# A change to a kernel

A Trainium2 kernel in Tile. Each change is traced through the code before it is run; then its result is given, and at the end why.

## The inputs

From the reference program:

~~~python
D_MODEL = 1024
BATCH = 1
SEQ = 512
DEPTH = 1
HEAD_DIM = 64
FOX_HEADS = 4
FOX_W = FOX_HEADS * HEAD_DIM
CONV_W = 256
CONV_K = 3
MLSTM_HEADS = 4
MLSTM_W = MLSTM_HEADS * HEAD_DIM
MLSTM_CHUNK = 64
SWA_Q_HEADS = 8
SWA_KV_HEADS = 2
SWA_W = SWA_Q_HEADS * HEAD_DIM
SWA_KV_W = SWA_KV_HEADS * HEAD_DIM
WINDOW = 128
Q_BLOCK = 128
REL_BUCKETS = 32
REL_MAX_DIST = 128
N_BRANCH = 4
D_FF = -(-8 * D_MODEL // (3 * 256)) * 256
EPS = 1e-6
SPLIT_SIZES = (FOX_W, FOX_W, FOX_W, FOX_HEADS,
               CONV_W, CONV_W, CONV_W,
               MLSTM_W, MLSTM_W, MLSTM_W, MLSTM_HEADS, MLSTM_HEADS, MLSTM_W,
               SWA_W, SWA_KV_W, SWA_KV_W,
               N_BRANCH * D_MODEL)
IN_COLS = sum(SPLIT_SIZES)
kernel_name = 'hybrid_fox_conv_mlstm_swa_block'
_drawn_inputs = setup_inputs
def setup_inputs(seed: int = 0) -> dict:
    key = jax.random.key(seed)
    ks = jax.random.split(key, 24)
    def nrm(k, shape, scale):
        return jax.random.normal(k, shape, jnp.float32) * scale
    return {
        'x': nrm(ks[0], (BATCH, SEQ, D_MODEL), 1.0),
        'rel_bias': nrm(ks[1], (REL_BUCKETS, SWA_Q_HEADS), 0.5),
        'attn_norm': 1.0 + nrm(ks[2], (DEPTH, D_MODEL), 0.05),
        'w_in': nrm(ks[3], (DEPTH, D_MODEL, IN_COLS), D_MODEL ** -0.5),
        'fox_f_bias': 3.0 + nrm(ks[4], (DEPTH, FOX_HEADS), 1.0),
        'fox_q_gain': 1.0 + nrm(ks[5], (DEPTH, HEAD_DIM), 0.05),
        'fox_k_gain': 1.0 + nrm(ks[6], (DEPTH, HEAD_DIM), 0.05),
        'conv_w': nrm(ks[7], (DEPTH, CONV_K, CONV_W), CONV_K ** -0.5),
        'mlstm_i_bias': nrm(ks[8], (DEPTH, MLSTM_HEADS), 0.1),
        'mlstm_f_bias': 4.0 + nrm(ks[9], (DEPTH, MLSTM_HEADS), 1.0),
        'mlstm_h_gain': 1.0 + nrm(ks[10], (DEPTH, MLSTM_W), 0.05),
        'swa_q_gain': 1.0 + nrm(ks[11], (DEPTH, HEAD_DIM), 0.05),
        'swa_k_gain': 1.0 + nrm(ks[12], (DEPTH, HEAD_DIM), 0.05),
        'swa_sinks': nrm(ks[13], (DEPTH, SWA_Q_HEADS), 1.0),
        'w_fox_out': nrm(ks[14], (DEPTH, FOX_W, D_MODEL), FOX_W ** -0.5),
        'w_conv_out': nrm(ks[15], (DEPTH, CONV_W, D_MODEL), CONV_W ** -0.5),
        'w_mlstm_out': nrm(ks[16], (DEPTH, MLSTM_W, D_MODEL), MLSTM_W ** -0.5),
        'w_swa_out': nrm(ks[17], (DEPTH, SWA_W, D_MODEL), SWA_W ** -0.5),
        'w_merge_out': nrm(ks[18], (DEPTH, D_MODEL, D_MODEL), D_MODEL ** -0.5),
        'ffn_norm': 1.0 + nrm(ks[19], (DEPTH, D_MODEL), 0.05),
        'w_gate': nrm(ks[20], (DEPTH, D_MODEL, D_FF), D_MODEL ** -0.5),
        'w_up': nrm(ks[21], (DEPTH, D_MODEL, D_FF), D_MODEL ** -0.5),
        'w_down': nrm(ks[22], (DEPTH, D_FF, D_MODEL), D_FF ** -0.5),
    }
def setup_inputs(seed=0):
    import zlib
    import numpy as np
    out = dict(_drawn_inputs(seed))
    spreads = {}
    factors = {'fox_q_gain': 7.141,
     'fox_k_gain': 7.031,
     'mlstm_i_bias': 64.0,
     'mlstm_h_gain': 4.112,
     'swa_q_gain': 8.0,
     'swa_k_gain': 8.0,
     'swa_sinks': 200.0,
     'rel_bias': 3.178}
    for name, (base, spread) in spreads.items():
        noise = np.random.default_rng([zlib.crc32(name.encode()), seed]).standard_normal(out[name].shape)
        drawn = base * np.exp(spread * noise) if base else spread * noise
        out[name] = __import__('jax').numpy.asarray(drawn.astype(out[name].dtype))
    for name, factor in factors.items():
        out[name] = (out[name] * factor).astype(out[name].dtype)
    return out
~~~

## The kernel

This version passes the check below. Parts that the changes do not touch are left out, as marked.

~~~python
from contextlib import ExitStack
import concourse.bass as bass
import concourse.tile as tile
from concourse import mybir
from concourse.masks import make_identity
from concourse._compat import with_exitstack
F32 = mybir.dt.float32
F32R = mybir.dt.float32r
BF16 = mybir.dt.bfloat16
AF = mybir.ActivationFunctionType
ALU = mybir.AluOpType
PSUM = bass.MemoryType.PSUM
DRAM = bass.MemoryType.DRAM
P = 128
D = 1024
NT = 512
NB = NT // P
KO = D // P
HD = 64
DFF = 2816
FB = DFF // P
EPS = 1e-6
NEG = -1.0e30
BIG = 3.0e38
LW = 384
FOX_H, ML_H, SWA_H, SWA_KV = 4, 4, 8, 2
NV = 396
C_AN, C_FN, C_FQ, C_FK, C_SQ, C_SK, C_HG, C_CW, C_GB = 0, 8, 16, 17, 18, 19, 20, 22, 28
N_COL = 29
TUNE = {
    "n_s": 58, "n_wk": 11, "w_raw": 4, "w_buf": 4, "w_ahead": 4, "mm": 4,
    "norm_lag": 18, "fox_p": 6, "fox_t": 4, "fox_v": 6, "swa_p": 10, "swa_t": 3, "swa_v": 5, "swa_d": 0,
    "ml_p": 4, "ml_v": 3, "ml_n": 8, "warm": 7, "xn_0": 3, "xn_p": 3,
}
@with_exitstack
def kernel_body(
    ctx: ExitStack,
    tc: tile.TileContext,
    xT: bass.AP,
    cols: bass.AP,
    sinks: bass.AP,
    rel_bias: bass.AP,
    onehot: bass.AP,
    w_tok: bass.AP,
    w_str: bass.AP,
    outT: bass.AP,
):
    nc = tc.nc
    const = ctx.enter_context(tc.tile_pool(name="const", bufs=1))
    big = ctx.enter_context(tc.tile_pool(name="big", bufs=1))
    psum = ctx.enter_context(tc.tile_pool(name="psum", bufs=1, space=PSUM))
    dram = ctx.enter_context(tc.tile_pool(name="dram", bufs=1, space=DRAM))
    N_S, N_WK = TUNE["n_s"], TUNE["n_wk"]
    W_RAW, W_BUF, W_AHEAD = TUNE["w_raw"], TUNE["w_buf"], TUNE["w_ahead"]
    def s_tile(name, dt=F32):
        return big.tile([P, NT], dt, tag="s", name=name, bufs=N_S)
    def wk(name, dt=F32):
        return big.tile([P, NT], dt, tag="wk", name=name, bufs=N_WK)
    def ps_mm(name):
        return psum.tile([P, NT], F32, tag="mm", name=name, bufs=TUNE["mm"])
    def ps_at(name):
        return psum.tile([P, NT], F32, tag="at", name=name, bufs=8 - TUNE["mm"])
    def small(name, n):
        return big.tile([P, n], F32, tag=f"sm{n}", name=name, bufs=4)
    nc.scalar.preload_act_table_set("natural_log_exp_and_others")
    col = const.tile([P, N_COL], F32, name="col")
    xc, wr = [], []
    for ko in range(KO):
        xc.append(wk(f"xc{ko}"))
        nc.sync.dma_start(xc[ko], xT[ko * P:(ko + 1) * P, :])
        if ko % 2 == 0:
            wr.append(big.tile([P, 2 * NV], F32, tag="wraw", name=f"wnr{ko}", bufs=W_RAW))
# ... lines 73 to 78 left out
    ident = const.tile([P, P], F32, name="ident")
    make_identity(nc, ident)
    ident_bf = const.tile([P, P], BF16, name="ident_bf")
    nc.gpsimd.tensor_copy(ident_bf, ident)
    ones = const.tile([P, 2], F32, name="ones")
    nc.gpsimd.memset(ones, 1.0)
    ones_r = const.tile([P, P], F32R, name="ones_r")
    nc.gpsimd.memset(ones_r.bitcast(F32), 1.0)
    blk = const.tile([P, P], F32R, name="blk")
# ... lines 88 to 90 left out
    mask_f = const.tile([P, P], F32, name="mask_f")
# ... lines 92 to 96 left out
    mask_bf = const.tile([P, P], BF16, name="mask_bf")
    nc.gpsimd.tensor_copy(mask_bf, mask_f)
    qgain = const.tile([P, 2], F32, name="qgain")
    nc.gpsimd.tensor_scalar(qgain[:, 0:1], col[:, C_FQ:C_FQ + 1], HD ** -0.5, None, op0=ALU.mult)
    nc.gpsimd.tensor_scalar(qgain[:, 1:2], col[:, C_SQ:C_SQ + 1], HD ** -0.5, None, op0=ALU.mult)
    def nc_table(name):
        tc.keep_in_program_order(nc.scalar.preload_act_table_set(name))
    def mm3(out, a, b, start, stop):
        nc.tensor.matmul(out, a[0], b[0], start=start, stop=False)
        nc.tensor.matmul(out, a[0], b[1], start=False, stop=False)
        nc.tensor.matmul(out, a[1], b[0], start=False, stop=stop)
    def split(hi, lo, src):
        nc.scalar.copy(hi, src)
        nc.vector.tensor_tensor(lo, src, hi.bitcast(F32), op=ALU.subtract)
    def scaled_split(hi, lo, src, scale):
        nc.scalar.activation(hi, src, AF.Copy, scale=scale)
        nc.vector.scalar_tensor_tensor(
            lo, src, scale, hi.bitcast(F32), op0=ALU.mult, op1=ALU.subtract)
    def rsqrt(v, out, y0, t):
        nc.scalar.activation(t, v, AF.Ln)
        nc.scalar.activation(y0, t, AF.Exp, scale=-0.5)
        nc.scalar.activation(t, y0, AF.Square)
        nc.vector.scalar_tensor_tensor(t, t, -0.5, v, op0=ALU.mult, op1=ALU.mult)
        nc.vector.scalar_tensor_tensor(out, t, 1.5, y0, op0=ALU.add, op1=ALU.mult)
    n_w = w_str.shape[0]
    stream = {"raw": 0, "split": 0, "raws": [], "ready": []}
    def w_load():
        i = stream["raw"]
        if i < n_w:
            stream["raw"] = i + 1
            raw = big.tile([P, 2 * NT], F32, tag="wraw", name=f"wr{i}", bufs=W_RAW)
            nc.sync.dma_start(raw, w_str[i])
            stream["raws"].append(raw)
    def w_split():
        i = stream["split"]
        if i >= n_w:
            return
        stream["split"] = i + 1
        while stream["raw"] <= min(i + W_RAW - 1, n_w - 1):
            w_load()
        hi = big.tile([P, 2 * NT], F32R, tag="whi", name=f"wh{i}", bufs=W_BUF)
        lo = big.tile([P, 2 * NT], F32R, tag="wlo", name=f"wl{i}", bufs=W_BUF)
        split(hi, lo, stream["raws"][i])
        for h in (slice(0, NT), slice(NT, 2 * NT)):
            stream["ready"].append((hi[:, h], lo[:, h]))
    def w_take():
        while len(stream["ready"]) <= W_AHEAD and stream["split"] < n_w:
            w_split()
        return stream["ready"].pop(0)
    def w_blk(w, j, n=P):
        return w[0][:, j * n:(j + 1) * n], w[1][:, j * n:(j + 1) * n]
    background, deferred = [], []
    pace = {"period": 4, "count": 0}
    def later(steps, fn):
        deferred.append([steps, fn])
    def bg():
        while background:
            try:
                next(background[0])
                return
            except StopIteration:
                background.pop(0)
    def tick():
        for d in deferred:
            d[0] -= 1
        due = [d for d in deferred if d[0] <= 0]
        for d in due:
            deferred.remove(d)
            d[1]()
        pace["count"] += 1
        if pace["count"] >= pace["period"] and not deferred:
            pace["count"] = 0
            bg()
    def flush(keep=0):
        while deferred:
            deferred.pop(0)[1]()
        while len(background) > keep:
            bg()
    warm = const.tile([P, NT], BF16, name="warm")
    nc.vector.memset(warm, 0.0)
    pw = ps_mm("warm_ps")
    for _ in range(TUNE["warm"]):
        nc.tensor.matmul(pw, warm[:, 0:P], warm, start=True, stop=True)
    xg = []
    ssq = wk("ssq")
    ps_n = [ps_at(f"psn{t}") for t in range(NB)]
    for ko in range(KO):
        g = col[:, C_AN + ko:C_AN + ko + 1]
        xh, xl = s_tile(f"xh{ko}", F32R), s_tile(f"xl{ko}", F32R)
        scaled_split(xh, xl, xc[ko], g)
        xg.append((xh, xl))
        half = slice((ko % 2) * NV, (ko % 2) * NV + NV)
        if ko % 2 == 0:
            wnh = big.tile([P, 2 * NV], F32R, tag="whi", name=f"wnh{ko}", bufs=W_BUF)
            wnl = big.tile([P, 2 * NV], F32R, tag="wlo", name=f"wnl{ko}", bufs=W_BUF)
            if ko:
                split(wnh, wnl, wr[ko // 2])
        if ko < 2:
            split(wnh[:, half], wnl[:, half], wr[0][:, half])
        wh, wl = wnh[:, half], wnl[:, half]
        for t in range(NB):
            tb = slice(t * P, (t + 1) * P)
            mm3(ps_n[t][:, 0:NV], (xh[:, tb], xl[:, tb]), (wh, wl), ko == 0, ko == KO - 1)
        if ko == 0:
            nc.scalar.activation(ssq, xc[ko], AF.Square)
        else:
            sq = wk(f"xsq{ko}")
            nc.scalar.activation(sq, xc[ko], AF.Square)
            nc.gpsimd.tensor_tensor(ssq, ssq, sq, op=ALU.add)
    rb_ = s_tile("r_b")
    epsv = s_tile("epsv")
    rcol = const.tile([P, NB], F32, name="rcol")
    def norm_rows(ssq, r_out, epsv_out, tag):
        pv = ps_mm(f"pv_{tag}")
        h, l = wk(f"sh_{tag}", F32R), wk(f"sl_{tag}", F32R)
        nc.vector.tensor_copy(h, ssq)
        nc.vector.tensor_tensor(l, ssq, h.bitcast(F32), op=ALU.subtract)
        nc.tensor.matmul(pv, ones_r, h, start=True, stop=False)
        nc.tensor.matmul(pv, ones_r, l, start=False, stop=True)
        v = wk(f"v_{tag}")
        nc.vector.tensor_scalar(v, pv, 1.0 / D, EPS, op0=ALU.mult, op1=ALU.add)
        if epsv_out is not None:
            nc.vector.tensor_scalar(epsv_out, v, EPS, None, op0=ALU.mult)
        rsqrt(v, r_out, wk(f"y0_{tag}"), wk(f"t_{tag}"))
    pc = ps_mm("pc")
    pcv = pc[:, 0:2 * NB].rearrange("p (t c) -> p t c", c=2)
    for t in range(NB):
        nc.tensor.matmul(pcv[:, t, :], ssq[:, t * P:(t + 1) * P], ones[:, 0:2], start=True, stop=True)
    vc, yc, tcl = small("vc", 4), small("yc", 4), small("tcl", 4)
    nc.vector.tensor_scalar(vc, pcv[:, :, 0], 1.0 / D, EPS, op0=ALU.mult, op1=ALU.add)
    rsqrt(vc, rcol, yc, tcl)
    norm_rows(ssq, rb_, epsv, "a")
    snk = const.tile([P, SWA_H], F32, name="snk")
    nc.sync.dma_start(snk, bass.AP(sinks.tensor, sinks.offset, [[0, P], [1, SWA_H]]))
    rb = const.tile([33, SWA_H], F32, name="rb")
    nc.gpsimd.memset(rb, NEG)
    nc.sync.dma_start(rb[0:32, :], rel_bias)
    oh = const.tile([33, LW], F32, name="oh")
    nc.sync.dma_start(oh, onehot)
    nsnk = const.tile([P, SWA_H], F32, name="nsnk")
    nc.gpsimd.tensor_scalar(nsnk, snk, -1.0, None, op0=ALU.mult)
    vf = [s_tile(f"vf{t}", F32R) for t in range(NB)]
    vs2 = [s_tile(f"vs{i}", F32R) for i in range(2)]
    vs = [vs2[t // 2][:, (t % 2) * 256:(t % 2) * 256 + 256] for t in range(NB)]
    gc = wk("gc")
    nc.gpsimd.memset(gc[:, 0:NB * 96], 0.0)
    gcv = gc[:, 0:NB * 96].rearrange("p (t g) -> p t g", g=96)
    for t in range(NB):
        r1 = rcol[:, t:t + 1]
        for v, c0, n in ((vf[t], 0, FOX_H), (vs[t], 256, SWA_KV)):
            vv = v.rearrange("p (h u d) -> p h u d", h=n, u=2)
            src = ps_n[t][:, c0:c0 + n * HD].rearrange("p (h d) -> p h d", h=n)
            scaled_split(vv[:, :, 0, :], vv[:, :, 1, :], src, r1)
        gdst = gcv[:, t, :].rearrange("p (a b) -> p a b", b=32)[:, :, 0:4]
        nc.vector.tensor_scalar(
            gdst, ps_n[t][:, 384:396].rearrange("p (a b) -> p a b", b=4), r1, None, op0=ALU.mult)
    d_rows = dram.tile([12, NT], F32, name="d_rows")
    acol = const.tile([P, NB, 4], F32, name="acol")
    negc, negm, gexp = [], [], []
    def bcast_row(name, row, part=P):
        t = s_tile(name)
        nc.scalar.dma_start(t, bass.AP(d_rows.tensor, d_rows.offset + row * NT, [[0, P], [1, NT]]))
        return t
    def gate_rows():
        yield
        pg = ps_at("pg")
# ... lines 263 to 273 left out
        on = wk("g_on")
# ... lines 275 to 284 left out
        nc.vector.tensor_copy(ai[32:36], u[64:68])
        nc.vector.tensor_tensor(ai[32:36], ai[32:36], c[32:36], op=ALU.subtract)
        m = wk("g_m")
        nc.vector.tensor_tensor_scan(m[32:36], on[32:36], ai[32:36], 0.0, op0=ALU.mult, op1=ALU.max)
        nc.vector.tensor_tensor(u[32:36], c[32:36], m[32:36], op=ALU.add)
        nc.scalar.activation(u[32:36], u[32:36], AF.Exp, scale=-1.0)
        nc.scalar.dma_start(d_rows[8:12], u[32:36])
        nc.vector.tensor_scalar(m[32:36], m[32:36], -1.0, None, op0=ALU.mult)
        nc.scalar.dma_start(d_rows[4:8], m[32:36])
        yield
        pa = ps_at("pa")
        for t in range(NB):
            nc.tensor.transpose(pa[:, t * 64:(t + 1) * 64], ai[0:64, t * P:(t + 1) * P], ident[0:64, 0:64])
        nc.vector.tensor_copy(acol, pa[:, 0:256].rearrange("p (t c) -> p t c", c=64)[:, :, 32:36])
        yield
    def ml_rows():
        for hh in range(ML_H):
            negm.append(bcast_row(f"negm{hh}", 4 + hh))
        for p in range(2):
            t = s_tile(f"gexp{p}")
            for j in range(2):
                nc.scalar.dma_start(
                    t[j * HD:(j + 1) * HD],
                    bass.AP(d_rows.tensor, d_rows.offset + (8 + 2 * p + j) * NT, [[0, HD], [1, NT]]))
            gexp.append(t)
    d_line = dram.tile([P, SWA_H, LW], F32, name="d_line")
    biasw = []
    def swa_bias_line():
        pl = ps_at("pl")
        nc.tensor.matmul(pl[0:SWA_H, 0:LW], rb, oh, start=True, stop=True)
        ln = wk("ln")
        nc.vector.tensor_copy(ln[0:SWA_H, 0:LW], pl[0:SWA_H, 0:LW])
        src = ln[0:SWA_H, 0:LW]
        src = bass.AP(src.tensor, src.offset, [src.ap[0], [0, P], [1, LW]])
        nc.scalar.dma_start(d_line.rearrange("p h w -> h p w"), src)
        yield
    def swa_bias_load():
        for i in range(4):
            t = s_tile(f"bw{i}")
            nc.scalar.dma_start(
                t.rearrange("p (h k) -> p h k", h=2),
                bass.AP(d_line.tensor, d_line.offset + 127 + 2 * i * LW,
                        [[SWA_H * LW - 1, P], [LW, 2], [1, 256]]))
            biasw.append(t)
    xn = []
    def normed_input(ko):
        t = wk(f"xs{ko}")
        nc.sync.dma_start(t, xT[ko * P:(ko + 1) * P, :])
        nc.gpsimd.tensor_tensor(t, t, rb_, op=ALU.mult)
        h, l = s_tile(f"xnh{ko}", F32R), s_tile(f"xnl{ko}", F32R)
        scaled_split(h, l, t, col[:, C_AN + ko:C_AN + ko + 1])
        xn.append((h, l))
    def proj(name, moving=None):
        ps = ps_mm(name)
        mv = moving or xn
        for ko in range(KO):
            if ko % 4 == 0:
                w = w_take()
            mm3(ps, w_blk(w, ko % 4), mv[ko], ko == 0, ko == KO - 1)
            tick()
        return ps
    def q_stack(name, src, scale=1.0):
        out = []
        for j in range(2):
            own, oth = slice(j * HD, j * HD + HD), slice(HD - j * HD, P - j * HD)
            t = s_tile(f"{name}q{j}", F32R)
            if scale == 1.0:
                split(t[own], t[oth], src[own])
            else:
                scaled_split(t[own], t[oth], src[own], scale)
            out.append(t)
        return out
    def k_stack(name, src):
        out = []
        for j in range(2):
            own, oth = slice(j * HD, j * HD + HD), slice(HD - j * HD, P - j * HD)
            a, b = s_tile(f"{name}a{j}", F32R), s_tile(f"{name}b{j}", F32R)
            nc.scalar.copy(a[own], src[own])
            nc.vector.tensor_copy(a[oth], a.bitcast(F32)[own])
            nc.vector.tensor_tensor(b[own], src[own], a.bitcast(F32)[own], op=ALU.subtract)
            nc.vector.tensor_copy(b[oth], b.bitcast(F32)[own])
            out.append((a, b))
        return out
    def head_normed(name, ps, gain, eps, then):
        qg, sq = s_tile(f"{name}g"), s_tile(f"{name}s")
        nc.scalar.activation(sq, ps, AF.Square)
        nc.scalar.activation(qg, ps, AF.Copy, scale=gain)
        s2 = sum_split(name, sq)
        later(TUNE["norm_lag"], lambda: head_normed_rest(name, qg, sq, s2, eps, then))
    def sum_split(name, sq):
        h, l = s_tile(f"{name}u", F32R), s_tile(f"{name}w", F32R)
        nc.vector.tensor_copy(h, sq)
        nc.gpsimd.tensor_tensor(l, sq, h.bitcast(F32), op=ALU.subtract)
        return h, l
    def head_sums(pm, s2):
        nc.tensor.matmul(pm, blk, s2[0], start=True, stop=False)
        nc.tensor.matmul(pm, blk, s2[1], start=False, stop=True)
    def head_normed_rest(name, qg, sq, s2, eps, then):
        pm = ps_at(f"{name}m")
        head_sums(pm, s2)
        v, y0 = wk(f"{name}v"), wk(f"{name}y")
        if eps is None:
            nc.vector.tensor_scalar(v, pm, 1.0 / HD, EPS, op0=ALU.mult, op1=ALU.add)
        else:
            nc.vector.scalar_tensor_tensor(v, pm, 1.0 / HD, eps, op0=ALU.mult, op1=ALU.add)
        rsqrt(v, sq, y0, sq)
        nc.gpsimd.tensor_tensor(qg, qg, sq, op=ALU.mult)
        then(qg)
    y = {}
    def pt_split(name, src, n):
        h, l = wk(f"{name}h", F32R), wk(f"{name}l", F32R)
        split(h[:, 0:n], l[:, 0:n], src)
        return h, l
    def staged(items, *stages):
        for i in range(len(items) + max(lag for lag, _ in stages)):
            for lag, fn in reversed(stages):
                if 0 <= i - lag < len(items):
                    fn(*items[i - lag])
            yield
# ... lines 404 to 422 left out
        def transposes(h, b):
            c0, n = b * P, NT - b * P
            pt = ps_at(f"ft{h}_{b}")
            for qt in range(b, NB):
                nc.tensor.transpose(
                    pt[:, (qt - b) * P:(qt - b + 1) * P], prob[h, qt][:, c0:c0 + P], ident)
            trans[h, b] = pt_split(f"fx{h}_{b}", pt[:, 0:n], n)
# ... lines 430 to 449 left out
    def swa_attention():
        ysw = []
        for g in range(SWA_KV):
            t = [big.tile([P, 2, NT], F32R, tag="ysw", name=f"ys{n}{g}", bufs=4) for n in "hl"]
# ... lines 454 to 456 left out
        def keys(b):
            return (0, 1) if b == 0 else ((b - 1) * P, 2)
# ... lines 459 to 495 left out
        def transposes(b, g):
            pp = prob.pop((b, g))
            for kk in range(keys(b)[1]):
                pt = ps_at(f"sx{b}_{g}_{kk}")
                for e in range(4):
                    c0 = (e % 2) * 256 + kk * P
                    nc.tensor.transpose(pt[:, e * P:(e + 1) * P], pp[e // 2][:, c0:c0 + P], ident)
                trans[b, g, kk] = pt_split(f"sy{b}_{g}_{kk}", pt, NT)
        def values(b, g):
            k0, nk = keys(b)
            po = ps_at(f"so{b}_{g}")
            for kk in range(nk):
                vv = vs[k0 // P + kk][:, g * P:(g + 1) * P]
                th = trans.pop((b, g, kk))
                nc.tensor.matmul(po, vv, th[0], start=kk == 0, stop=False)
                nc.tensor.matmul(po, vv, th[1], start=False, stop=kk == nk - 1)
            tmp, ys = wk(f"sv{b}_{g}"), wk(f"sw{b}_{g}")
            nc.scalar.copy(tmp[0:HD], po[HD:P])
            pov, tmv = (t.rearrange("p (i j t) -> p i j t", i=2, j=2) for t in (po, tmp))
            ysv = ys[:, 0:256].rearrange("p (i t) -> p i t", i=2)
            for j in range(2):
                nc.vector.tensor_tensor(ysv[j * HD:(j + 1) * HD], pov[0:HD, :, j, :], tmv[0:HD, :, j, :], op=ALU.add)
            yh, yl = ysw[g]
            tb = slice(b * P, (b + 1) * P)
            split(yh[:, :, tb], yl[:, :, tb], ysv)
        items = [(b, g) for b in range(NB) for g in range(SWA_KV)]
        yield from staged(items, (0, scores), (TUNE["swa_t"], transposes), (TUNE["swa_v"], values))
    def ml_attention(pair):
        weights, outs, hs = {}, {}, {}
        def scores(h, b):
            q2, (ka, kb) = mq[h // 2][h % 2], mk[h // 2][h % 2]
            c0, n = b * P, NT - b * P
            ps = ps_at(f"ms{h}_{b}")
            nc.tensor.matmul(ps[:, 0:n], ka[:, c0:c0 + P], q2[:, c0:NT], start=True, stop=False)
            nc.tensor.matmul(ps[:, 0:n], kb[:, c0:c0 + P], q2[:, c0:NT], start=False, stop=True)
            e = wk(f"me{h}_{b}")
            nc.vector.tensor_scalar(e[:, 0:n], negm[h][:, c0:NT], acol[:, b, h:h + 1], 0.0,
                                    op0=ALU.add, op1=ALU.min)
            nc.scalar.activation(e[:, 0:n], e[:, 0:n], AF.Exp)
            nc.gpsimd.affine_select(
                out=e[:, 0:P], in_=e[:, 0:P], pattern=[[1, P]], compare_op=ALU.is_ge,
                fill=0.0, base=0, channel_multiplier=-1)
            nc.vector.tensor_tensor(e[:, 0:n], ps[:, 0:n], e[:, 0:n], op=ALU.mult)
            weights[h, b] = pt_split(f"mx{h}_{b}", e[:, 0:n], n)
        def values(h, b):
            p = h // 2
            c0, n = b * P, NT - b * P
            if b == 0:
                outs[h] = ps_at(f"mo{h}")
            po, th, vv = outs[h], weights.pop((h, b)), vm[b]
            mm3(po[:, c0:NT], (vv[0][:, h * P:(h + 1) * P], vv[1][:, h * P:(h + 1) * P]),
                (th[0][:, 0:n], th[1][:, 0:n]), b == 0, b == NB - 1)
            if b < NB - 1 or h % 2 == 0:
                return
            pe, po = outs[h - 1], outs[h]
            dn, hh, sq = wk(f"mdn{p}"), wk(f"mh{p}"), wk(f"msq{p}")
            nc.scalar.activation(dn[0:HD], pe[HD:P], AF.Abs)
            nc.scalar.activation(dn[HD:P], po[0:HD], AF.Abs)
            nc.vector.tensor_tensor(dn, dn, gexp[p], op=ALU.max)
            for t in range(NB):
                nc.vector.reciprocal(dn[:, t * P:(t + 1) * P], dn[:, t * P:(t + 1) * P])
            nc.vector.tensor_tensor(hh[0:HD], pe[0:HD], dn[0:HD], op=ALU.mult)
            nc.vector.tensor_tensor(hh[HD:P], po[HD:P], dn[HD:P], op=ALU.mult)
            nc.scalar.activation(sq, hh, AF.Square)
            hs[p] = (dn, hh, sq, sum_split(f"ms{p}", sq))
        def normed(h, b):
            if b < NB - 1 or h % 2 == 0:
                return
            p = h // 2
            dn, hh, sq, s2 = hs[p]
            pm = ps_at(f"mpm{p}")
            head_sums(pm, s2)
            v = wk(f"mv{p}")
            nc.vector.tensor_scalar(v, pm, 1.0 / HD, EPS, op0=ALU.mult, op1=ALU.add)
            rsqrt(v, sq, dn, sq)
            nc.vector.scalar_tensor_tensor(hh, hh, col[:, C_HG + p:C_HG + p + 1], sq, op0=ALU.mult, op1=ALU.mult)
            nc.vector.scalar_tensor_tensor(hh, mo[p], 1.0, hh, op0=ALU.add, op1=ALU.mult)
            yh, yl = s_tile(f"ymh{p}", F32R), s_tile(f"yml{p}", F32R)
            scaled_split(yh, yl, hh, 0.5)
            y["mlstm"].append((yh, yl))
        items = [(2 * pair + j, b) for j in range(2) for b in range(NB)]
        yield from staged(items, (0, scores), (TUNE["ml_v"], values), (TUNE["ml_n"], normed))
    y["fox"], y["conv"], y["swa"], y["mlstm"] = [], [], [], []
    fq, fk, sq_, sk, mq, mk, mo, vm = [], [], [], [], [], [], [], []
# ... lines 580 to 586 left out
        ps = proj(f"pfk{p}", xg)
        head_normed(f"fk{p}", ps, col[:, C_FK:C_FK + 1], epsv, lambda k, p=p: fk.append(k_stack(f"fk{p}", k)))
        ps = proj(f"pfq{p}", xg)
        head_normed(f"fq{p}", ps, qgain[:, 0:1], epsv, lambda q, p=p: fq.append(q_stack(f"fq{p}", q)))
    for p in range(2):
        ps = proj(f"pcu{p}")
        u = wk(f"cu{p}")
        nc.scalar.copy(u, ps)
        ps = proj(f"pcc{p}")
        z = wk(f"cz{p}")
        nc.vector.tensor_tensor(z, ps, u, op=ALU.mult)
# ... lines 598 to 601 left out
        nc.scalar.activation(u, z, AF.Copy, scale=cw[2])
        nc.vector.scalar_tensor_tensor(u[:, 1:], z[:, :-1], cw[1], u[:, 1:], op0=ALU.mult, op1=ALU.add)
        nc.vector.scalar_tensor_tensor(u[:, 2:], z[:, :-2], cw[0], u[:, 2:], op0=ALU.mult, op1=ALU.add)
        ps = proj(f"pcb{p}")
        nc.vector.tensor_tensor(u, ps, u, op=ALU.mult)
        yh, yl = s_tile(f"ych{p}", F32R), s_tile(f"ycl{p}", F32R)
# ... lines 608 to 610 left out
    merged = []
    def gated(br, last, period=0, then=None):
        ys = y[br]
        nk = len(ys)
        per = 4 // nk
        w_out = None
        for d in range(KO):
            if d % per == 0:
                w_out = w_take()
            pg = proj(f"g{br}{d}")
            po = ps_mm(f"o{br}{d}")
            for k in range(nk):
                mm3(po, w_blk(w_out, (d % per) * nk + k), ys[k], k == 0, k == nk - 1)
                tick()
            t = wk(f"t{br}{d}")
            nc.scalar.activation(t, pg, AF.Tanh, scale=0.5)
            if acc[d] is None:
                acc[d] = s_tile(f"acc{d}")
                nc.vector.scalar_tensor_tensor(acc[d], t, 1.0, po, op0=ALU.add, op1=ALU.mult)
            else:
                nc.vector.scalar_tensor_tensor(t, t, 1.0, po, op0=ALU.add, op1=ALU.mult)
                nc.gpsimd.tensor_tensor(acc[d], acc[d], t, op=ALU.add)
            if last:
                mh, ml = s_tile(f"mgh{d}", F32R), s_tile(f"mgl{d}", F32R)
                scaled_split(mh, ml, acc[d], 0.5)
                merged.append((mh, ml))
            if d == TUNE["swa_d"] and then is not None:
                pace["period"] = period
                background.append(then())
    gated("conv", False)
    flush()
    swa_bias_load()
    nc_table("natural_log_exp_and_others")
    ps = proj("psk")
    head_normed("sk", ps, col[:, C_SK:C_SK + 1], None, lambda k: sk.extend(k_stack("sk", k)))
    for p in range(4):
        ps = proj(f"psq{p}")
        head_normed(f"sq{p}", ps, qgain[:, 1:2], None, lambda q, p=p: sq_.append(q_stack(f"sq{p}", q)))
    gated("fox", False, TUNE["swa_p"], swa_attention)
    wv = [w_take() for _ in range(4)]
    for t in range(NB):
        ps = ps_mm(f"pmv{t}")
        tb = slice(t * P, (t + 1) * P)
        for ko in range(KO):
            w = wv[ko // 2]
            mm3(ps[:, 0:256], (xn[ko][0][:, tb], xn[ko][1][:, tb]), w_blk(w, ko % 2, 256), ko == 0, ko == KO - 1)
            if ko % 2:
                tick()
        vh, vl = s_tile(f"vmh{t}", F32R), s_tile(f"vml{t}", F32R)
        vhv, vlv = (v.rearrange("p (g u d) -> p g u d", g=2, u=4) for v in (vh, vl))
        nc.gpsimd.memset(vhv[:, :, 1:3, :].bitcast(F32), 1.0)
        nc.gpsimd.memset(vlv[:, :, 1:3, :].bitcast(F32), 0.0)
        src = ps[:, 0:256].rearrange("p (g u d) -> p g u d", g=2, u=2)
        for j in range(2):
            split(vhv[:, :, 3 * j, :], vlv[:, :, 3 * j, :], src[:, :, j, :])
        vm.append((vh, vl))
    ml_rows()
    for p in range(2):
        ps = proj(f"pmk{p}")
        mk.append(k_stack(f"mk{p}", ps))
        ps = proj(f"pmq{p}")
        mq.append(q_stack(f"mq{p}", ps, HD ** -0.5))
        ps = proj(f"pmo{p}")
        t = s_tile(f"mo{p}")
        nc.scalar.activation(t, ps, AF.Tanh, scale=0.5)
        mo.append(t)
        if p == 0:
            flush()
            pace["period"] = TUNE["ml_p"]
        background.append(ml_attention(p))
    gated("swa", False)
    flush()
    gated("mlstm", True)
    x2, x2g = [], []
    ssq2 = wk("ssq2")
    for d in range(KO):
        xr = wk(f"xr{d}")
        nc.scalar.dma_start(xr, xT[d * P:(d + 1) * P, :])
        ps = proj(f"mg{d}", merged)
        t = s_tile(f"x2_{d}")
        nc.vector.tensor_tensor(t, ps, xr, op=ALU.add)
        x2.append(t)
        xh, xl = s_tile(f"x2h{d}", F32R), s_tile(f"x2l{d}", F32R)
        scaled_split(xh, xl, t, col[:, C_FN + d:C_FN + d + 1])
        x2g.append((xh, xl))
        if d == 0:
            nc.scalar.activation(ssq2, t, AF.Square)
        else:
            sq = wk(f"x2sq{d}")
            nc.scalar.activation(sq, t, AF.Square)
            nc.gpsimd.tensor_tensor(ssq2, ssq2, sq, op=ALU.add)
    r2 = s_tile("r2")
    act = []
    for f in range(FB):
        pg = proj(f"fg{f}", x2g)
        if f == 0:
            norm_rows(ssq2, r2, None, "f")
        pu = proj(f"fu{f}", x2g)
        gt, ut = wk(f"gt{f}"), wk(f"ut{f}")
        nc.vector.tensor_tensor(gt, pg, r2, op=ALU.mult)
        nc.scalar.activation(gt, gt, AF.Silu)
        nc.vector.tensor_tensor(ut, pu, r2, op=ALU.mult)
        nc.gpsimd.tensor_tensor(ut, ut, gt, op=ALU.mult)
        ah, al = s_tile(f"ah{f}", F32R), s_tile(f"al{f}", F32R)
        split(ah, al, ut)
        act.append((ah, al))
    w, j = None, 0
    for d in range(KO):
        ps = ps_mm(f"dn{d}")
        for f in range(FB):
            if j % 4 == 0:
                w = w_take()
            mm3(ps, w_blk(w, j % 4), act[f], f == 0, f == FB - 1)
            j += 1
        o = wk(f"o{d}")
        n = NT // 2 if d == KO - 1 else NT
        for c in range(0, NT, n):
            nc.vector.tensor_tensor(o[:, c:c + n], ps[:, c:c + n], x2[d][:, c:c + n], op=ALU.add)
            nc.sync.dma_start(outT[d * P:(d + 1) * P, c:c + n], o[:, c:c + n])
_INS = ["xT", "cols", "sinks", "rel_bias", "onehot", "w_tok", "w_str"]
_OUTS = [((D, NT), "float32")]
_TC = {"schedule_with_timeline_sim": True}
def _layout(inputs):
    import numpy as np
    i = {k: np.asarray(v) for k, v in inputs.items()}
    f32 = i["x"].dtype
    w_in = i["w_in"][0]
    sizes = [("fq", 256), ("fk", 256), ("fv", 256), ("ff", 4), ("cu", 256), ("cb", 256), ("cc", 256),
             ("mq", 256), ("mk", 256), ("mv", 256), ("mi", 4), ("mf", 4), ("mo", 256),
             ("sq", 512), ("sk", 128), ("sv", 128), ("g", 4096)]
    part, o = {}, 0
    for n, s in sizes:
        part[n] = w_in[:, o:o + s]
        o += s
    def blocks(w):
        k, m = w.shape
        return w.reshape(k // P, P, m // P, P).transpose(2, 1, 0, 3).reshape(m // P, P, k)
    def out_blocks(w):
        k, m = w.shape
        b = blocks(w)
        n = NT // k
        return b.reshape(m // P // n, n, P, k).transpose(0, 2, 1, 3).reshape(m // P // n, P, NT)
    w_tok = np.concatenate([part["fv"], part["sv"], part["ff"], part["mf"], part["mi"]], axis=1)
    w_tok = w_tok.reshape(KO // 2, 2, P, NV).transpose(0, 2, 1, 3).reshape(KO // 2, P, 2 * NV)
    B = {n: blocks(part[n]) for n in ("fq", "fk", "cu", "cb", "cc", "mq", "mk", "mo", "sq", "sk", "g")}
    seq = []
    def add(*tiles):
        for t in tiles:
            seq.extend(t.reshape(P, -1, NT).transpose(1, 0, 2))
# ... lines 760 to 763 left out
    def gates(br, w):
        ob = out_blocks(w)
        per = NT // w.shape[0]
        for d in range(KO):
            if d % per == 0:
                add(ob[d // per])
            add(B["g"][br * KO + d])
# ... lines 771 to 783 left out
    w_str = np.stack(seq).reshape(-1, 2, P, NT).transpose(0, 2, 1, 3).reshape(-1, P, 2 * NT)
# ... lines 785 to 787 left out
    for c, n in ((C_FQ, "fox_q_gain"), (C_FK, "fox_k_gain"), (C_SQ, "swa_q_gain"), (C_SK, "swa_k_gain")):
        cols[:, c] = np.tile(i[n][0], 2)
# ... lines 790 to 794 left out
    oh = np.zeros((33, LW), np.float32)
# ... lines 796 to 807 left out
def kernel(**inputs):
# ... lines 809 to 816 left out
    for name in _INS:
        a = _np.ascontiguousarray(laid[name])
        arrays[f"in_{name}_dram"] = a
        args.append(nc.dram_tensor(f"in_{name}_dram", a.shape, _mybir.dt.from_np(a.dtype), kind="ExternalInput").ap())
    for i, (shape, dtype) in enumerate(_OUTS):
        dt = _mybir.dt.from_np(_np.dtype(dtype))
        args.append(nc.dram_tensor(f"out_{i}_dram", shape, dt, kind="ExternalOutput").ap())
# ... lines 824 to 829 left out
~~~

## The check

Each version is built for the chip and then run in the instruction-level simulator with its race detector on. The run must end, and the outputs must be finite and agree with the reference within bounds. A version can fail by a data race, a semaphore race, a deadlock, NaN or inf, wrong values, a read of memory that it has not written, or a refusal by the build. The simulator fills memory that was never written with NaN and refuses most reads of bytes that still belong to an earlier tile. Tile gives a tile its slot at its first write; tiles of one tag take their slots in the order in which the code first writes them, while other ready work may be reordered; a deadlock over slots is found when the kernel is built.

## Change 1, to the kernel above

~~~diff
--- before.py
+++ after.py
@@ -25,6 +25,8 @@
 LW = 384
 FOX_H, ML_H, SWA_H, SWA_KV = 4, 4, 8, 2
 NV = 396
+MG0, FF0, DN0 = 65, 73, 117
+MG_ORDER = (0, 4, 1, 5, 2, 6, 3, 7)
 C_AN, C_FN, C_FQ, C_FK, C_SQ, C_SK, C_HG, C_CW, C_GB = 0, 8, 16, 17, 18, 19, 20, 22, 28
 N_COL = 29
 TUNE = {
@@ -118,14 +120,15 @@
         nc.scalar.activation(t, y0, AF.Square)
         nc.vector.scalar_tensor_tensor(t, t, -0.5, v, op0=ALU.mult, op1=ALU.mult)
         nc.vector.scalar_tensor_tensor(out, t, 1.5, y0, op0=ALU.add, op1=ALU.mult)
-    n_w = w_str.shape[0]
+    order = list(range(MG0)) + [MG0 + d for d in MG_ORDER] + list(range(DN0, w_str.shape[0]))
+    n_w = len(order)
     stream = {"raw": 0, "split": 0, "raws": [], "ready": []}
     def w_load():
         i = stream["raw"]
         if i < n_w:
             stream["raw"] = i + 1
             raw = big.tile([P, 2 * NT], F32, tag="wraw", name=f"wr{i}", bufs=W_RAW)
-            nc.sync.dma_start(raw, w_str[i])
+            nc.sync.dma_start(raw, w_str[order[i]])
             stream["raws"].append(raw)
     def w_split():
         i = stream["split"]
@@ -207,7 +210,7 @@
     epsv = s_tile("epsv")
     rcol = const.tile([P, NB], F32, name="rcol")
     def norm_rows(ssq, r_out, epsv_out, tag):
-        pv = ps_mm(f"pv_{tag}")
+        pv = ps_at(f"pv_{tag}")
         h, l = wk(f"sh_{tag}", F32R), wk(f"sl_{tag}", F32R)
         nc.vector.tensor_copy(h, ssq)
         nc.vector.tensor_tensor(l, ssq, h.bitcast(F32), op=ALU.subtract)
@@ -307,24 +310,22 @@
                     t[j * HD:(j + 1) * HD],
                     bass.AP(d_rows.tensor, d_rows.offset + (8 + 2 * p + j) * NT, [[0, HD], [1, NT]]))
             gexp.append(t)
-    d_line = dram.tile([P, SWA_H, LW], F32, name="d_line")
+    d_line = dram.tile([SWA_H, LW], F32, name="d_line")
     biasw = []
     def swa_bias_line():
         pl = ps_at("pl")
         nc.tensor.matmul(pl[0:SWA_H, 0:LW], rb, oh, start=True, stop=True)
         ln = wk("ln")
         nc.vector.tensor_copy(ln[0:SWA_H, 0:LW], pl[0:SWA_H, 0:LW])
-        src = ln[0:SWA_H, 0:LW]
-        src = bass.AP(src.tensor, src.offset, [src.ap[0], [0, P], [1, LW]])
-        nc.scalar.dma_start(d_line.rearrange("p h w -> h p w"), src)
+        nc.scalar.dma_start(d_line, ln[0:SWA_H, 0:LW])
         yield
     def swa_bias_load():
         for i in range(4):
             t = s_tile(f"bw{i}")
             nc.scalar.dma_start(
                 t.rearrange("p (h k) -> p h k", h=2),
-                bass.AP(d_line.tensor, d_line.offset + 127 + 2 * i * LW,
-                        [[SWA_H * LW - 1, P], [LW, 2], [1, 256]]))
+                bass.AP(d_line.tensor, d_line.offset + 2 * i * LW,
+                        [[1, P], [LW, 2], [1, 256]]))
             biasw.append(t)
     xn = []
     def normed_input(ko):
@@ -343,12 +344,20 @@
             mm3(ps, w_blk(w, ko % 4), mv[ko], ko == 0, ko == KO - 1)
             tick()
         return ps
-    def q_stack(name, src, scale=1.0):
+    def rev(t):
+        n = t.shape[-1]
+        return bass.AP(t.tensor, t.offset + P - 1, [t.ap[0], [P, n // P], [-1, P]])
+    def q_stack(name, src, scale=1.0, falling=False):
         out = []
         for j in range(2):
             own, oth = slice(j * HD, j * HD + HD), slice(HD - j * HD, P - j * HD)
             t = s_tile(f"{name}q{j}", F32R)
-            if scale == 1.0:
+            if falling:
+                s3 = src[own].rearrange("p (b t) -> p b t", t=P)
+                hi, lo = rev(t[own]), rev(t[oth])
+                nc.scalar.copy(hi, s3)
+                nc.vector.tensor_tensor(lo, s3, rev(t.bitcast(F32)[own]), op=ALU.subtract)
+            elif scale == 1.0:
                 split(t[own], t[oth], src[own])
             else:
                 scaled_split(t[own], t[oth], src[own], scale)
@@ -516,8 +525,8 @@
             for j in range(2):
                 nc.vector.tensor_tensor(ysv[j * HD:(j + 1) * HD], pov[0:HD, :, j, :], tmv[0:HD, :, j, :], op=ALU.add)
             yh, yl = ysw[g]
-            tb = slice(b * P, (b + 1) * P)
-            split(yh[:, :, tb], yl[:, :, tb], ysv)
+            ysr = bass.AP(ysv.tensor, ysv.offset + P - 1, [ysv.ap[0], ysv.ap[1], [-1, P]])
+            split(yh[:, :, b * P:(b + 1) * P], yl[:, :, b * P:(b + 1) * P], ysr)
         items = [(b, g) for b in range(NB) for g in range(SWA_KV)]
         yield from staged(items, (0, scores), (TUNE["swa_t"], transposes), (TUNE["swa_v"], values))
     def ml_attention(pair):
@@ -645,7 +654,7 @@
     head_normed("sk", ps, col[:, C_SK:C_SK + 1], None, lambda k: sk.extend(k_stack("sk", k)))
     for p in range(4):
         ps = proj(f"psq{p}")
-        head_normed(f"sq{p}", ps, qgain[:, 1:2], None, lambda q, p=p: sq_.append(q_stack(f"sq{p}", q)))
+        head_normed(f"sq{p}", ps, qgain[:, 1:2], None, lambda q, p=p: sq_.append(q_stack(f"sq{p}", q, falling=True)))
     gated("fox", False, TUNE["swa_p"], swa_attention)
     wv = [w_take() for _ in range(4)]
     for t in range(NB):
@@ -681,35 +690,131 @@
     gated("swa", False)
     flush()
     gated("mlstm", True)
-    x2, x2g = [], []
+    ff_raw, ff_op = {}, {}
+    def ff_load(f):
+        if f >= FB:
+            return
+        r1 = big.tile([P, 2, NT], F32, tag="wraw", name=f"fr{f}", bufs=W_RAW)
+        r2_ = big.tile([P, 2, NT], F32, tag="wraw", name=f"fs{f}", bufs=W_RAW)
+        src = w_str[FF0 + 2 * f:FF0 + 2 * f + 2]
+        nc.sync.dma_start(r1, src[:, :, 0:NT].rearrange("i p c -> p i c"))
+        nc.sync.dma_start(r2_, src[:, :, NT:].rearrange("i p c -> p i c"))
+        ff_raw[f] = (r1, r2_)
+    def ff_sums(f):
+        if f >= FB:
+            return
+        r1, r2_ = ff_raw[f]
+        ta = big.tile([P, 2, NT], F32, tag="ysw", name=f"fta{f}", bufs=4)
+        t4 = big.tile([P, 2, NT], F32, tag="ysw", name=f"ftb{f}", bufs=4)
+        sub = lambda o, p, q: nc.gpsimd.tensor_tensor(o, p, q, op=ALU.subtract)
+        sub(ta[:, 0], r1[:, 1], r1[:, 0])
+        sub(ta[:, 1], r2_[:, 1], r1[:, 1])
+        sub(r1[:, 1], r2_[:, 1], ta[:, 0])
+        sub(t4[:, 0], r2_[:, 0], r1[:, 1])
+        ff_raw[f] = (r1, ta, r2_, t4[:, 0:1])
+    def ff_split(f, j):
+        if f >= FB:
+            return
+        src = ff_raw[f][j]
+        n = src.shape[1]
+        hi = big.tile([P, 2, NT], F32R, tag="whi", name=f"fh{f}_{j}", bufs=W_BUF)
+        lo = big.tile([P, 2, NT], F32R, tag="wlo", name=f"fl{f}_{j}", bufs=W_BUF)
+        split(hi[:, 0:n], lo[:, 0:n], src)
+        names = (("b11", "t2"), ("t1", "t3"), ("b21", "b22"), ("t4",))[j]
+        for i, nm in enumerate(names):
+            ff_op[f, nm] = (hi[:, i], lo[:, i])
+    HT = NT // 2
+    x2 = [None] * KO
+    xg_f = [None] * KO
+    left = {n: [None] * 4 for n in ("a11", "a12", "a22", "s1", "s2", "s3", "s4")}
+    a11 = [[s_tile(f"a11{n}{i}", F32R) for n in "hl"] for i in range(2)]
     ssq2 = wk("ssq2")
-    for d in range(KO):
+    def left_pair(k):
+        lo_, hi_ = xg_f[k], xg_f[k + 4]
+        ss = [s_tile(f"ls{k}{i}") for i in range(2)]
+        sv = [ss[i // 2][:, (i % 2) * HT:(i % 2) * HT + HT] for i in range(4)]
+        t1, t2 = slice(0, HT), slice(HT, NT)
+        nc.gpsimd.tensor_tensor(sv[0], lo_[:, t2], hi_[:, t2], op=ALU.add)
+        nc.gpsimd.tensor_tensor(sv[1], sv[0], lo_[:, t1], op=ALU.subtract)
+        nc.gpsimd.tensor_tensor(sv[2], lo_[:, t1], lo_[:, t2], op=ALU.subtract)
+        nc.gpsimd.tensor_tensor(sv[3], hi_[:, t1], sv[1], op=ALU.subtract)
+        c = slice((k % 2) * HT, (k % 2) * HT + HT)
+        h, l = a11[k // 2]
+        split(h[:, c], l[:, c], lo_[:, t1])
+        left["a11"][k] = (h[:, c], l[:, c])
+        h, l = s_tile(f"a2h{k}", F32R), s_tile(f"a2l{k}", F32R)
+        split(h, l, hi_)
+        left["a12"][k], left["a22"][k] = (h[:, t1], l[:, t1]), (h[:, t2], l[:, t2])
+        for i in range(2):
+            h, l = s_tile(f"lh{k}{i}", F32R), s_tile(f"ll{k}{i}", F32R)
+            split(h, l, ss[i])
+            left[f"s{2 * i + 1}"][k], left[f"s{2 * i + 2}"][k] = (h[:, t1], l[:, t1]), (h[:, t2], l[:, t2])
+    for n, d in enumerate(MG_ORDER):
         xr = wk(f"xr{d}")
         nc.scalar.dma_start(xr, xT[d * P:(d + 1) * P, :])
         ps = proj(f"mg{d}", merged)
         t = s_tile(f"x2_{d}")
         nc.vector.tensor_tensor(t, ps, xr, op=ALU.add)
-        x2.append(t)
-        xh, xl = s_tile(f"x2h{d}", F32R), s_tile(f"x2l{d}", F32R)
-        scaled_split(xh, xl, t, col[:, C_FN + d:C_FN + d + 1])
-        x2g.append((xh, xl))
-        if d == 0:
+        x2[d] = t
+        xg_f[d] = s_tile(f"xgf{d}")
+        nc.scalar.activation(xg_f[d], t, AF.Copy, scale=col[:, C_FN + d:C_FN + d + 1])
+        if n == 0:
             nc.scalar.activation(ssq2, t, AF.Square)
         else:
             sq = wk(f"x2sq{d}")
             nc.scalar.activation(sq, t, AF.Square)
             nc.gpsimd.tensor_tensor(ssq2, ssq2, sq, op=ALU.add)
+        if n % 2:
+            left_pair(d - 4)
+        if n == 4:
+            ff_load(0)
+        if n == 5:
+            ff_sums(0)
+        if n == 6:
+            ff_load(1)
+            ff_split(0, 0)
+            ff_split(0, 1)
+        if n == 7:
+            ff_split(0, 2)
+            ff_split(0, 3)
     r2 = s_tile("r2")
     act = []
+    def product(ps, w, a, start, stop):
+        for k in range(4):
+            wb = slice(k * P, (k + 1) * P)
+            (wh, wl), (ah, al) = w, left[a][k]
+            nc.tensor.matmul(ps, wh[:, wb], ah, start=start and k == 0, stop=False, skip_group_check=True)
+            nc.tensor.matmul(ps, wh[:, wb], al, start=False, stop=False, skip_group_check=True)
+            nc.tensor.matmul(ps, wl[:, wb], ah, start=False, stop=stop and k == 3, skip_group_check=True)
     for f in range(FB):
-        pg = proj(f"fg{f}", x2g)
+        op = lambda n: ff_op.pop((f, n))
+        bA, bB, bC = ps_mm(f"fa{f}")[:, 0:HT], ps_at(f"fb{f}")[:, 0:HT], ps_mm(f"fc{f}")[:, 0:HT]
+        gt, ut = wk(f"gt{f}"), wk(f"ut{f}")
+        t1, t2 = slice(0, HT), slice(HT, NT)
+        ff_load(f + 2)
+        ff_sums(f + 1)
+        product(bA, op("b11"), "a11", True, True)
+        nc.scalar.copy(gt[:, t2], bA)
+        product(bB, op("t2"), "s2", True, True)
+        nc.vector.tensor_tensor(ut[:, t1], gt[:, t2], bB, op=ALU.add)
+        ff_split(f + 1, 0)
+        product(bC, op("t1"), "s1", True, True)
         if f == 0:
             norm_rows(ssq2, r2, None, "f")
-        pu = proj(f"fu{f}", x2g)
-        gt, ut = wk(f"gt{f}"), wk(f"ut{f}")
-        nc.vector.tensor_tensor(gt, pg, r2, op=ALU.mult)
+        product(bB, op("t3"), "s3", False, True)
+        nc.vector.tensor_tensor(ut[:, t2], gt[:, t2], bB, op=ALU.add)
+        nc.vector.tensor_tensor(ut[:, t2], ut[:, t2], bC, op=ALU.add)
+        ff_split(f + 1, 1)
+        product(bA, op("b21"), "a12", False, True)
+        product(bB, op("t4"), "a22", False, True)
+        nc.vector.tensor_tensor(gt[:, t2], gt[:, t2], bB, op=ALU.add)
+        nc.gpsimd.tensor_tensor(gt[:, t2], gt[:, t2], r2[:, t2], op=ALU.mult)
+        nc.vector.tensor_tensor(gt[:, t1], bA, r2[:, t1], op=ALU.mult)
         nc.scalar.activation(gt, gt, AF.Silu)
-        nc.vector.tensor_tensor(ut, pu, r2, op=ALU.mult)
+        product(bC, op("b22"), "s4", False, True)
+        nc.vector.tensor_tensor(ut[:, t1], ut[:, t1], bC, op=ALU.add)
+        ff_split(f + 1, 2)
+        ff_split(f + 1, 3)
         nc.gpsimd.tensor_tensor(ut, ut, gt, op=ALU.mult)
         ah, al = s_tile(f"ah{f}", F32R), s_tile(f"al{f}", F32R)
         split(ah, al, ut)
@@ -725,7 +830,8 @@
         o = wk(f"o{d}")
         n = NT // 2 if d == KO - 1 else NT
         for c in range(0, NT, n):
-            nc.vector.tensor_tensor(o[:, c:c + n], ps[:, c:c + n], x2[d][:, c:c + n], op=ALU.add)
+            nc.vector.tensor_tensor(o[:, c:c + n], ps[:, c:c + n], r2[:, c:c + n], op=ALU.mult)
+            nc.vector.tensor_tensor(o[:, c:c + n], o[:, c:c + n], x2[d][:, c:c + n], op=ALU.add)
             nc.sync.dma_start(outT[d * P:(d + 1) * P, c:c + n], o[:, c:c + n])
 _INS = ["xT", "cols", "sinks", "rel_bias", "onehot", "w_tok", "w_str"]
 _OUTS = [((D, NT), "float32")]
~~~

### Trace

1. The diff in order.
 - New constants MG0=65, FF0=73, DN0=117 and MG_ORDER.
 - Weight stream: `order` leaves out rows 73..116, and `n_w = len(order)`.
 - `norm_rows`: `pv` moves from tag mm to tag at.
 - `d_line` shrinks to [8, 384]. It is stored by one plain DMA and loaded with partition step 1 and no 127 offset.
 - `q_stack(falling=True)` writes queries reversed within each 128 block, and `values` reads `ysv` reversed.
 - `ff_load`, `ff_sums` and `ff_split` use tags wraw (4), ysw (4), whi (4) and wlo (4).
 - `left_pair` adds many tiles of tag s (58).
 - The mg loop runs in MG_ORDER.
 - The FF loop becomes seven half-width products over banks bA, bB and bC.
 - The down loop multiplies by r2 before adding x2.

2. Do the constants match the row counts? One proj is two takes, which is one row. Fox q/k give 4 rows, conv 6, gated conv 8+2, sk/sq 5, gated fox 10, wv 2, m k/q/o 6, gated swa 8+4, gated mlstm 10: the sum is 65. mg adds 8, giving 73, and FF adds 44, giving 117. The down stage has 8*22/4 = 44 takes, 22 rows, giving 139. So n_w = 73+22 = 95. Row FF0+2f is gate f and the next is up f, the order in which the old loop took them. `_layout` is partly left out, but the old takes fix this.

3. Bias line: the old element for partition p, column k was line position 127 + k - p. The new one is p + k. With queries reversed, partition p holds token 127-p, so 127 + k - (127-p) = p + k. The highest index is 127+255 = 382 < 384. `rev` starts at offset 127 and steps -1 within each block. The reversed read of `ysv` starts at 127, ends at 0 and keeps step P over i. The transposes carry the reversed query into the column, so the final reversal restores order. `scores` is left out; it shows nothing against this.

4. Is the seven-product algebra right? sv = A21+A22, that minus A11, A11-A21, A12-S2. ta0 = B12-B11, ta1 = B22-B12, r1[:,1] = B22-T1 = T2, and t4 = B21-T2. Gate t1 = A11B11+A12B21. Gate t2 = M1+S2T2+S3T3+A22(B21-T2). Up t2 = M1+S2T2+S3T3+S1T1. Up t1 = M1+S2T2+S1T1+S4B22. These are the Winograd forms. Leaving r2 off `ut` is made good by the r2 product in the down loop, per token column.

5. PSUM: bA, bB and bC are three separate tiles. Each is opened by one `start=True`, and later products add with start False. The Trainium skill's PSUM page says such matmuls add where has_written is set, and that engine reads leave the bits alone. GpSimd reads only SBUF in `ff_sums`, `left_pair` and `gt*r2`. No fault here.

6. How far is the stream ahead when FF begins? `w_take` splits while `len(ready) <= 4`, so at take k the split count s satisfies 2s-(k-1) >= 5, giving s = ceil((k+4)/2). The last mg take is k=146, so s=75: order rows 0..74 are split. Before row i is split, `while stream["raw"] <= min(i + W_RAW - 1, ...)` issues loads up to row i+3. For i=74 this is row 77. Rows 73..77 are all down rows. Rows 73 and 74 hold two whi/wlo slots; 75, 76 and 77 are wraw tiles read only by splits written in the down loop.

7. Does whi survive with two slots for FF? The write order near the boundary is 72, 73, fh0_0, fh0_1, 74, fh0_2, fh0_3, fh1_0. Row 74 takes row 72's slot after the n=7 matmuls, which do not need row 74. fh0_2 takes fh0_0's slot after the b11 and t2 products, and fh0_3 takes fh0_1's after t3. fh1_0 and fh1_1 follow t4 and b22. This rotation keeps moving.

8. Does wraw survive? The write order is 74, fr0, fs0, 75, 76, fr1, fs1, 77, fr2, fs2. After n=4 the slots hold {72,73,74,fr0}.
 - Split 72 frees one for fs0: {73,74,fr0,fs0}.
 - Split 73 frees one for 75: {74,fr0,fs0,75}.
 - `ff_sums(0)` and `ff_split(0, 0)` end fr0, and 76 enters: {74,fs0,75,76}.
 - Split 74 lets in fr1: {fs0,75,76,fr1}.
 - `ff_split(0, 2)` ends fs0, and fs1 enters: {75,76,fr1,fs1}.
 - `ff_split(1, 0)` ends fr1, and 77 enters: {75,76,fs1,77}.
 - `ff_split(1, 2)` ends fs1, and fr2 enters: {75,76,77,fr2}.
 fs2 now needs a slot.

9. Can any of those four be released? fr2 is read by `sub(ta[:, 1], r2_[:, 1], r1[:, 1])` and by `ff_split(2, 0)`, both of which need fs2's data first. Row 75 is released by its split, whose whi tile is first written after every fh tile up to f=21 in code order, and fh2_0 needs `ff_sums(2)`, which needs fs2. Rows 76 and 77 come later still. Every holder waits on fs2, and fs2 waits on a holder. No reordering of other ready work opens this, since a tag's first writes keep code order. The cycle closes.

10. Tag s, checked separately. Live through FF: x2 8, r2 1, a11 4, a2h/a2l 8, lh/ll 16 = 37, leaving 21 of 58. Act needs 44. The old loop held 8+16+1 = 25, leaving 33, so 16 pairs fit and only ut16..ut21 waited in wk (11 slots) until x2g was freed. Now 10 pairs and ah10 fit, and ut10 onward stay in wk. By f=20, ut10..ut19 plus gt20 fill all 11 and ut20 has no slot, while the left operands stay alive to f=21. This is a second cycle over slots.

11. Weighing: the algebra, the reversal, the row constants and the PSUM groups close. The wraw cycle at fs2 is certain from the counts on every schedule and comes first, with the s/wk cycle behind it. Both are slot waits that the build detects, before any value is computed. The forecast is a deadlock reported at build.

Verdict before the run: it deadlocks (chance of passing: 4 in 100).

### Result

The version deadlocked.

~~~text
DeadlockException: Deadlock detected!
Tile pv_a_319 (needed by I-324, InstMatmult from kernel.py::217) is waiting for a slot of tag 'at' of pool 'psum' (bufs=4); all of that tag's slots are held by psn0_130, psn1_131, psn2_132, psn3_133.
Tile wh8_792 (needed by I-794, InstTensorCopy from kernel.py::111) is waiting for a slot of tag 'whi' of pool 'big' (bufs=4); all of that tag's slots are held by wh4_517, wh5_596, wh6_670, wh7_732.
Tile wr12_864 (needed by I-865, InstDMACopy from kernel.py::131) is waiting for a slot of tag 'wraw' of pool 'big' (bufs=4); all of that tag's slots are held by wr10_730, wr11_790, wr8_594, wr9_668.
If the tiles on a line above must be live at the same time, raise bufs= for their tag or give some of them another tag.
  line 930, in kernel: with _tile.TileContext(nc, **_TC) as tc:
~~~

## Trying a fix

`pv_a` needs a slot of `at`, and `psn0` to `psn3` hold all 4. Their last readers fill `vf`, `vs2` and `gc`, coded after `norm_rows(ssq, rb_, epsv, "a")`. First writes keep code order within tags `s` and `wk`, so those wait for `rb_`, `epsv` and `v_a`, which need `pv_a`: a cycle, set off by `pv = ps_at(...)`. Call "a" needs `mm`; call "f" can keep `at`. The `whi` and `wraw` lines are streams stalled behind it. The same slip recurs twice. Down rows 73 to 77 enter `wraw` and `whi` before FF, so `n_w` must stop at `FF0` until FF ends. In `s`, 37 live tiles leave 21 for 44 act tiles, and 11 `wk` slots cannot hold the rest; spilling `x2` to DRAM makes it 29 and 29.

~~~diff
--- before.py
+++ after.py
@@ -122,5 +122,5 @@
         nc.vector.scalar_tensor_tensor(out, t, 1.5, y0, op0=ALU.add, op1=ALU.mult)
     order = list(range(MG0)) + [MG0 + d for d in MG_ORDER] + list(range(DN0, w_str.shape[0]))
-    n_w = len(order)
+    n_w = FF0
     stream = {"raw": 0, "split": 0, "raws": [], "ready": []}
     def w_load():
@@ -211,5 +211,5 @@
     rcol = const.tile([P, NB], F32, name="rcol")
     def norm_rows(ssq, r_out, epsv_out, tag):
-        pv = ps_at(f"pv_{tag}")
+        pv = ps_mm(f"pv_{tag}") if tag == "a" else ps_at(f"pv_{tag}")
         h, l = wk(f"sh_{tag}", F32R), wk(f"sl_{tag}", F32R)
         nc.vector.tensor_copy(h, ssq)
@@ -725,5 +725,5 @@
             ff_op[f, nm] = (hi[:, i], lo[:, i])
     HT = NT // 2
-    x2 = [None] * KO
+    x2d = dram.tile([D, NT], F32, name="x2d")
     xg_f = [None] * KO
     left = {n: [None] * 4 for n in ("a11", "a12", "a22", "s1", "s2", "s3", "s4")}
@@ -754,7 +754,7 @@
         nc.scalar.dma_start(xr, xT[d * P:(d + 1) * P, :])
         ps = proj(f"mg{d}", merged)
-        t = s_tile(f"x2_{d}")
+        t = wk(f"x2_{d}")
         nc.vector.tensor_tensor(t, ps, xr, op=ALU.add)
-        x2[d] = t
+        nc.sync.dma_start(x2d[d * P:(d + 1) * P, :], t)
         xg_f[d] = s_tile(f"xgf{d}")
         nc.scalar.activation(xg_f[d], t, AF.Copy, scale=col[:, C_FN + d:C_FN + d + 1])
@@ -820,6 +820,9 @@
         split(ah, al, ut)
         act.append((ah, al))
+    n_w = len(order)
     w, j = None, 0
     for d in range(KO):
+        xd = wk(f"xd{d}")
+        nc.scalar.dma_start(xd, x2d[d * P:(d + 1) * P, :])
         ps = ps_mm(f"dn{d}")
         for f in range(FB):
@@ -832,5 +835,5 @@
         for c in range(0, NT, n):
             nc.vector.tensor_tensor(o[:, c:c + n], ps[:, c:c + n], r2[:, c:c + n], op=ALU.mult)
-            nc.vector.tensor_tensor(o[:, c:c + n], o[:, c:c + n], x2[d][:, c:c + n], op=ALU.add)
+            nc.vector.tensor_tensor(o[:, c:c + n], o[:, c:c + n], xd[:, c:c + n], op=ALU.add)
             nc.sync.dma_start(outT[d * P:(d + 1) * P, c:c + n], o[:, c:c + n])
 _INS = ["xT", "cols", "sinks", "rel_bias", "onehot", "w_tok", "w_str"]
~~~

`pv_a` gets a free `mm` bank. FF holds at most two `fr`/`fs` pairs in 4 `wraw` slots. With 29 `s` slots free, 14 pairs and `ah14` fit; `ut14` to `ut21` and `gt21` take 9 of 11 `wk` slots, then the left operands free 28 for the remaining 15 tiles. SBUF size is unchanged. The risks are the DRAM round trip of x2, and the reversed queries against the left-out `scores`, which no run has yet tested. Chance of passing: 80 in 100.

The patched version passed the check.

The check passes, so the `pv_a` cycle is gone; the patched version was not run on a chip. The `n_w` and `x2d` hunks were not tested alone. "Down rows 73 to 77 enter `wraw` and `whi`" is too wide: only 73 and 74 reach `whi`. The patch cures the fault but gives up loading down rows ahead of FF's own weights and keeping `x2` in SBUF. Calling `norm_rows` "a" after the loop that reads `psn` would, by the same slot rules, also break the first cycle; that was not run.

## Why change 1 failed

Two rules from the check's text decide the case: a tile takes its slot at its first write, and first writes within one tag keep code order, while only other ready work may be reordered. Before the change `pv` took its slot from tag mm, where no tile waited for a line after `norm_rows`, so `rb_` and `epsv` could be written while the four `psn` tiles were still unread.

On a chip. The build stops while the instructions are being ordered, so no program exists and nothing reaches a chip.

The trace in hindsight. The verdict was right, but by a wrong cause. Step 1 listed the move of `pv` to tag at, and no step tested it. Step 5 says "No fault here" of PSUM after looking at bA, bB, bC and GpSimd's reads alone. Step 11 says the wraw cycle at fs2 "comes first"; the build stopped while the weight stream was at `wr12`, far before FF. The counts in steps 2, 6 and 8 recompute. The cycles of steps 8 to 10 were never reached by a run: the patched version removes the conditions for both, so its pass agrees with those steps and does not prove them. Steps 2 and 3 touched left-out lines and said so.

To carry over. When a tile is moved to another tag, count the tiles of that tag live at the point of its first write, at every call of the helper, and find where each is last read. If they fill the tag and every one of those last reads waits on the moved tile, the build deadlocks.
